# A change to a kernel

A Trainium2 kernel in raw Bass. Each change is traced through the code before it is run; then its result is given, and at the end why.

## The inputs

From the reference program:

~~~python
D_MODEL = 1024
BATCH = 1
SEQ = 256
DEPTH = 1
MLA_HEADS = 8
QK_NOPE_DIM = 64
QK_ROPE_DIM = 32
QK_HEAD_DIM = QK_NOPE_DIM + QK_ROPE_DIM
V_HEAD_DIM = 64
Q_LORA_RANK = 256
KV_LORA_RANK = 128
ROPE_THETA = 10000.0
Q_BLOCK = 128
MLA_OUT = MLA_HEADS * V_HEAD_DIM
MLA_IN = Q_LORA_RANK + KV_LORA_RANK + QK_ROPE_DIM
RWKV_HEADS = 8
RWKV_HEAD_DIM = 64
RWKV_DIM = RWKV_HEADS * RWKV_HEAD_DIM
DECAY_LORA = 64
ICLR_LORA = 64
VRES_LORA = 32
GATE_LORA = 128
RWKV_GN_EPS = 64e-5
RWKV_IN = 3 * RWKV_DIM + DECAY_LORA + ICLR_LORA + GATE_LORA
N_IN = MLA_IN + RWKV_IN
MIX_DIM = MLA_OUT + RWKV_DIM
N_EXPERTS = 32
TOP_K = 4
D_FF_EXPERT = D_MODEL
SWIGLU_LIMIT = 7.0
SWIGLU_ALPHA = 1.702
EXPERT_BLOCK = 128
DEEPNORM_ALPHA = (2 * DEPTH) ** 0.25
DEEPNORM_BETA = (8 * DEPTH) ** -0.25
LN_EPS = 1e-5
RMS_EPS = 1e-6
DEPTH_2 = 2
D_MIX = D_MODEL
HEAD_DIM = 64
FOX_WIDTH = D_MIX // 4
DIL_WIDTH = D_MIX // 4
HGRN_WIDTH = D_MIX // 2
FOX_HEADS = FOX_WIDTH // HEAD_DIM
HGRN_EXPAND = 128
def setup_inputs(seed=0):
    out = dict(first_inputs(seed))
    for name, value in second_inputs(seed + 1).items():
        if name != "x":
            out[name + "_2"] = value
    return out
def setup_inputs(seed=0):
    import zlib
    import numpy as np
    out = dict(_drawn_inputs(seed))
    spreads = {}
    factors = {'q_norm_g': 3.226,
     'kv_norm_g': 3.079,
     'mla_out_g': 2.913,
     'rwkv_w2': 4.918,
     'rwkv_a2': 3.145,
     'rwkv_k_k': 5.948,
     'rwkv_k_a': 5.257,
     'rwkv_gn_g': 4.098,
     'rwkv_gn_b': 4.517,
     'router_b': 3.451,
     'exp_b1': 7.83,
     'exp_b2': 5.177,
     'ffn1_norm_2': 4.718,
     'mix_norm_2': 4.033,
     'hgrn_lower_bounds_2': 32.443,
     'hgrn_out_norm_2': 24.764,
     'ffn2_norm_2': 5.658,
     'final_norm_2': 8.212}
    for name, (base, spread) in spreads.items():
        noise = np.random.default_rng([zlib.crc32(name.encode()), seed]).standard_normal(out[name].shape)
        drawn = base * np.exp(spread * noise) if base else spread * noise
        out[name] = jnp.asarray(drawn.astype(out[name].dtype))
    for name, factor in factors.items():
        out[name] = (out[name] * factor).astype(out[name].dtype)
    return out
~~~

## The kernel

This version passes the check below. Parts that the changes do not touch are left out, as marked.

~~~python
from contextlib import ExitStack
import numpy as np
import concourse.bass as bass
from concourse import mybir
ALU = mybir.AluOpType
ACT = mybir.ActivationFunctionType
F32 = mybir.dt.float32
F32R = mybir.dt.float32r
I32 = mybir.dt.int32
U8 = mybir.dt.uint8
AX_X = mybir.AxisListType.X
P = 128
T = 256
TT = T // P
D = 1024
DC = D // P
# ... lines 17 to 19 left out
QK = NOPE + ROPE
# ... lines 21 to 27 left out
E = 32
# ... lines 29 to 32 left out
LAYERS = 2
# ... lines 34 to 61 left out
NEG = -1.0e30
def shape_constants():
    i = np.arange(P)
    f = np.float32
    base, rwkv = {}, {}
    base["ident"] = np.eye(P)
    base["ones"] = np.ones((P, P))
    base["heads64"] = (i[:, None] // 64 == i[None] // 64)
    r = np.zeros((P, P))
# ... lines 71 to 74 left out
    base["rot_dil"] = r
    r = np.zeros((P, ROPE))
    for d in range(0, ROPE, 2):
        r[NOPE + d + 1, d] = -1
        r[NOPE + d, d + 1] = 1
    base["rot_mla"] = r
# ... lines 81 to 95 stand in the diff
    base["rev"] = np.tile(E - np.arange(E), (P, 1))
    inv = (np.float32(10000.0) ** (-np.arange(0, ROPE, 2, dtype=f) / f(ROPE))).astype(f)
    col = np.zeros((P, 1))
    col[NOPE:NOPE + ROPE, 0] = np.repeat(inv, 2)
    base["freq_mla"] = col
    inv = (np.float32(500000.0) ** (-np.arange(0, 16, 2, dtype=f) / f(16))).astype(f)
    col = np.zeros((P, 1))
# ... lines 103 to 105 left out
    base["freq_dil"] = col
    base["half_of"] = (i[:, None] // 32 % 2 == i[None] // 64)
    base["expert_of"] = (i[:, None] % 32 == np.arange(E)[None])
    same = i[:, None] // CH == i[None] // CH
# ... lines 110 to 123 left out
    at, where = 0, {}
    for name, a in parts.items():
        where[name] = (at, a.shape[1])
# ... lines 127 to 129 left out
BASE_AT, BASE_N = columns(BASE_PARTS)
RWKV_AT, RWKV_N = columns(RWKV_PARTS)
NLEV = 8
ROWS_A = [("emb_ln_g", 8), ("emb_ln_b", 8), ("ada_b", 48), ("q_norm_g", 2), ("kv_norm_g", 1), ("mla_out_g", 4),
          ("rwkv_mu", 14), ("rwkv_w0", 4), ("rwkv_a0", 4), ("rwkv_k_k", 4), ("rwkv_k_a", 4), ("rwkv_r_k", 4),
          ("rwkv_gn_g", 4), ("rwkv_gn_b", 4), ("ln1_g", 8)]
ROWS_B = [("ln1_b", 8), ("c", 8), ("ln2_g", 8), ("ln2_b", 8), ("ffn1_norm_2", 16), ("mix_norm_2", 16),
          ("hgrn_lower_bounds_2", 8), ("hgrn_out_norm_2", 8), ("ffn2_norm_2", 16), ("final_norm_2", 8)]
def row_places(rows, base):
    at, out = base, {}
# ... lines 140 to 147 left out
class Steps:
    def __init__(self, engine, sem, own):
        self.engine, self.sem, self.own, self.count = engine, sem, own, {}
    def tell(self, ins, name):
        self.count[name] = self.count.get(name, 0) + 1
        ins.then_inc(self.sem(name), 1)
    def step(self, ins, name=None):
        name = name or self.own
        self.tell(ins, name)
        self.engine.wait_ge(self.sem(name), self.count[name])
# ... lines 158 to 166 left out
    def sem(self, name):
        return self.pool[self.names.setdefault(name, len(self.names))]
# ... lines 169 to 175 left out
def build(nc, A, out, stop=None):
    with ExitStack() as ctx:
        names = {}
        def sb(name, shape, dt=F32, where=ctx):
            names[name] = names.get(name, 0) + 1
            if names[name] > 1:
                name = f"{name}_{names[name]}"
            return where.enter_context(nc.sbuf_tensor(name, shape, dt))
        xT = sb("xT", [P, DC, T])
        hT = sb("hT", [P, DC, T])
        base = sb("base", [P, BASE_N])
# ... lines 187 to 190 left out
        bank = [ctx.enter_context(nc.psum_tensor(f"bank{i}", [P, 512], F32)) for i in range(8)]
# ... lines 192 to 199 left out
        def const(name):
            at, n = BASE_AT[name]
            return base[:, at:at + n]
        ident, ones, heads64 = const("ident"), const("ones"), const("heads64")
# ... lines 204 to 207 left out
        def load_unit(sp, kind, n, src, c=None):
# ... lines 209 to 251 left out
        small = ctx.enter_context(nc.semaphore("small_weights_loaded"))
# ... lines 253 to 255 left out
        with ExitStack() as c1, Stage(nc, pool) as S:
            x_in = ps[:, 0:2 * D // T, :].rearrange("p (a c) t -> p a (c t)", a=TT)
            rows = sb("param_rows", [P, 2, P], where=c1)
# ... lines 259 to 264 left out
            h_parts = [sb(f"h_{part}", [P, DC, T], F32R, where=c1) for part in ("high", "low")]
            w_parts = [sb(f"w_{part}", [P, 3, DC, P], F32R, where=c1) for part in ("high", "low")]
# ... lines 267 to 282 left out
            def tile_low(dve, n):
                dve.wait_ge(sem("high_ready"), n + 1)
                nc.vector.tensor_tensor(w_parts[1][:, n % 3, :, :], tile_weights(n), w_parts[0][:, n % 3, :, :].bitcast(F32),
                                        ALU.subtract).then_inc(sem("low_ready"), 1)
            @S.block.sync
            def _(sp):
                sp.dma_start(rows[:, :, :], A["param_rows"].rearrange("(a p) d -> p a d", p=P)).then_inc(sem("rows_loaded"), 16)
                sp.dma_start(base[:, 0:FIRST], A["const_base"][:, 0:FIRST]).then_inc(sem("base_loaded"), 16)
                for a in range(TT):
                    sp.dma_start(x_in[:, a, :], A["x"][0][P * a:P * a + P, :]).then_inc(sem(f"x_loaded{a}"), 16)
                for n in range(ADA_THIRD):
                    load_ada(sp, 0, n)
                for n in range(IN_UNITS):
                    at = 0 if n == 0 else 416 + 256 * (n - 1)
                    load_unit(sp, "in", n, cols8(A["w_in"][0], at), DC)
                    if n == 0:
                        sp.dma_start(base[:, FIRST:BASE_N], A["const_base"][:, FIRST:BASE_N]).then_inc(small, 16)
# ... lines 300 to 302 left out
            def _(act):
                st = Steps(act, sem, "act_step")
                act.dma_start(w_kv[:, :, :], cols8(A["w_in"][0], QLORA, KVLORA + NOPE)).then_inc(sem("kv_loaded"), 16)
                act.dma_start(w_uq[:, :, :], A["w_uq"][0].rearrange("(c p) n -> p c n", p=P)).then_inc(small, 16)
                act.dma_start(w_uk[:, :], A["w_uk"][0]).then_inc(small, 16)
                act.dma_start(w_uv[:, :], A["w_uv"][0]).then_inc(small, 16)
                act.dma_start(posi[NOPE:QK, :], A["positions"].to_broadcast([ROPE, T])).then_inc(small, 16)
# ... lines 310 to 339 left out
            def _(dve):
# ... lines 341 to 365 left out
                dst, bias = mod_third(0)
# ... lines 367 to 386 left out
            def _(pe):
                pe.wait_ge(sem("base_loaded"), 16)
                pe.wait_ge(sem("rows_loaded"), 16)
                nc.tensor.transpose(bank[1][:, 0:N_B], rows[0:N_B, 1, :], ident[0:N_B, 0:N_B]).then_inc(sem("params_turned"), 1)
                nc.tensor.transpose(bank[0][:, 0:N_A], rows[0:N_A, 0, :], ident[0:N_A, 0:N_A]).then_inc(sem("params_turned"), 1)
# ... lines 392 to 420 left out
        KEYS = (P, T)
        AT_KEYS = (0, P)
        def attention(n, scale):
            def tensor(pe, S, lhs, rhs, v):
                sem = S.sem
                def scores(h):
                    if h >= 2:
                        pe.wait_ge(sem("masked"), h - 1)
# ... lines 429 to 431 left out
                def turn(h):
                    pe.wait_ge(sem("probs_scaled"), h + 1)
# ... lines 434 to 437 left out
                    ins.then_inc(sem("probs_turned"), 1)
# ... lines 439 to 453 left out
            def vector(dve, st, S, mask, dst):
# ... lines 455 to 460 left out
                    st.step(nc.vector.tensor_tensor(S.masked[:, b, :], bank[b][:, 0:3 * P], mask, ALU.add), "masked")
# ... lines 462 to 465 left out
                def divide(h):
# ... lines 467 to 469 left out
                    for a in range(TT):
                        part = S.probs[:, b, AT_KEYS[a]:AT_KEYS[a] + KEYS[a]]
                        ins = nc.vector.tensor_scalar(part, part, S.den[:, b, a:a + 1], None, ALU.mult)
                    st.tell(ins, "probs_scaled")
                def take(pair):
                    dve.wait_ge(sem("out_ready"), 2 * pair + 2)
# ... lines 476 to 485 left out
            def scalar(act, st, S):
                sem = S.sem
                def exps(h):
                    b = h % 2
                    act.wait_ge(sem("peak_ready"), h + 1)
                    if h >= 2:
                        act.wait_ge(sem("probs_turned"), h - 1)
# ... lines 493 to 498 left out
                for h in range(n):
                    act.wait_ge(sem("probs_turned"), h + 1)
# ... lines 501 to 507 left out
            S.masked = sb("masked", [P, 2, 3 * P], where=where)
            S.probs = sb("probs", [P, 2, 3 * P], where=where)
            S.turned = sb("turned", [P, 2, 3 * P], where=where)
            S.peak = sb("peak", [P, 2, TT], where=where)
            S.shift = sb("shift", [P, 2, TT], where=where)
            S.den = sb("den", [P, 2, TT], where=where)
# ... lines 514 to 522 left out
        with ExitStack() as c3, Stage(nc, pool) as S:
            sem = S.sem
            sq = sb("sq", [P, 4, T], where=c3)
            root = sb("root", [P, 2, T], where=c3)
# ... lines 527 to 530 left out
            posf = sb("posf", [QK, T], where=c3)
# ... lines 532 to 537 left out
            def _(sp):
                sp.dma_start(lora[0:64, :], A["rwkv_w2"][0]).then_inc(recurrence_in, 16)
                sp.dma_start(lora[64:128, :], A["rwkv_a2"][0]).then_inc(recurrence_in, 16)
                sp.dma_start(g2[:, :], A["rwkv_g2"][0]).then_inc(recurrence_in, 16)
                for n in range(ADA_THIRD):
                    load_ada(sp, 2, n)
                for n in range(8):
                    k = (n + 4) % 8
                    sp.wait_ge(used, UNIT[("ada2", n)] + 1)
                    sp.dma_start(ring[:, k, :], A["exp_w1"][0, 0, P * k:P * k + P, :]).then_inc(loaded[k], 16)
            @S.block.tensor
            def _(pe):
# ... lines 550 to 555 left out
                pe.wait_ge(sem("squares"), 2)
                for c in range(2):
                    nc.tensor.matmul(bank[6][:, 0:T], ones, sq[:, c, :], start=(c == 0), stop=(c == 1))
                nc.tensor.matmul(bank[7][:, 0:T], ones, sq[:, 2, :], start=True, stop=True).then_inc(sem("sums"), 1)
# ... lines 560 to 603 left out
                ins.then_inc(sem("sums"), 1)
# ... lines 605 to 609 left out
                act.wait_ge(sem("sums"), 1)
# ... lines 611 to 630 left out
                act.wait_ge(sem("sums"), 2)
                st.tell(nc.scalar.activation(root[:, 0, :], bank[6][:, 0:T], ACT.Sqrt, bias=1e-6, scale=1.0 / 512), "roots")
            @S.block.vector
            def _(dve):
# ... lines 635 to 659 left out
                dst, bias = mod_third(1)
# ... lines 661 to 672 left out
                dst, bias = mod_third(2)
# ... lines 674 to 698 left out
        with ExitStack() as c4, Stage(nc, pool) as S:
# ... lines 700 to 720 left out
                pe.wait_ge(sem("squares"), 1)
# ... lines 722 to 745 left out
            def _(act):
# ... lines 747 to 749 left out
                for m in range(HP):
                    act.wait_ge(sem("decay_ready"), m // 2 * 2 + 2)
                    ins = nc.scalar.activation(sig[:, T * m:T * m + T], bank[m // 2][:, T * (m % 2):T * (m % 2) + T], ACT.Sigmoid,
                                               bias=par("rwkv_w0", m))
                st.tell(ins, "acts_done")
                for m in range(HP):
                    act.wait_ge(sem("iclr_ready"), m // 2 * 2 + 2)
                    ins = nc.scalar.activation(iclr[:, T * m:T * m + T], bank[2 + m // 2][:, T * (m % 2):T * (m % 2) + T], ACT.Sigmoid,
                                               bias=par("rwkv_a0", m))
# ... lines 759 to 815 left out
        for half in range(2):
            with ExitStack() as c5, Stage(nc, pool) as S:
                sem = S.sem
                mats = [x.rearrange("p (s t) -> p s t", t=P) for x in ring_scratch]
                lt, a3, a2, a4, low, inv_t, inv, low_b = mats
# ... lines 821 to 848 left out
                def _(pe):
                    def token(a):
                        return slice(P * a, P * a + P)
                    for src, b0 in ((beta, 0), (kappa, 4)):
                        for h2 in range(2):
                            for hp in range(2):
                                for a in range(TT):
                                    rows = slice(64 * h2, 64 * h2 + 64)
# ... lines 857 to 859 left out
                    for h2 in range(2):
                        pe.wait_ge(sem("products_taken"), 2 * h2 + 1)
                        for hp in range(2):
                            for a in range(TT):
                                rows = slice(64 * h2, 64 * h2 + 64)
# ... lines 865 to 912 left out
                    for ph in range(2):
                        rows = slice(64 * ph, 64 * ph + 64)
# ... lines 915 to 919 left out
                    for ph in range(2):
                        rows = slice(64 * ph, 64 * ph + 64)
# ... lines 922 to 964 left out
                def _(act):
# ... lines 966 to 980 left out
                    for ph in range(2):
                        act.wait_ge(sem("m_ready"), ph + 1)
                        for h2 in range(2):
                            rows = slice(64 * h2, 64 * h2 + 64)
# ... lines 985 to 988 left out
                    for c in range(1, NCH):
                        act.wait_ge(sem("state_ready"), c)
                        for h2 in range(2):
                            rows = slice(64 * h2, 64 * h2 + 64)
# ... lines 993 to 997 left out
                def _(dve):
# ... lines 999 to 1016 left out
                    for q in range(2):
                        part = slice(4 * q, 4 * q + 4)
# ... lines 1019 to 1023 left out
                    for n, b in enumerate(LEVELS):
                        for q in range(2):
                            dve.wait_ge(sem("growth"), 2 * n + q + 1)
                            part = slice(4 * q, 4 * q + 4)
# ... lines 1028 to 1058 left out
        with ExitStack() as c6, Stage(nc, pool) as S:
# ... lines 1060 to 1067 left out
            def _(pe):
                for j in range(2):
                    nc.tensor.matmul(bank[j][:, :], heads64, flat(o[:, 2 * j:2 * j + 2, :]), start=True, stop=True).then_inc(sem("means"), 1)
                for j in range(2):
                    pe.wait_ge(sem("squares"), j + 1)
                    nc.tensor.matmul(bank[2 + j][:, :], heads64, flat(sq[:, 2 * j:2 * j + 2, :]), start=True, stop=True).then_inc(sem("vars"), 1)
            @S.block.scalar
            def _(act):
                for j in range(2):
                    act.wait_ge(sem("centered"), j + 1)
                    nc.scalar.activation(flat(sq[:, 2 * j:2 * j + 2, :]), flat(o[:, 2 * j:2 * j + 2, :]), ACT.Square).then_inc(sem("squares"), 1)
                for j in range(2):
                    act.wait_ge(sem("vars"), j + 1)
                    nc.scalar.activation(flat(sq[:, 2 * j:2 * j + 2, :]), bank[2 + j][:, :], ACT.Sqrt, bias=64e-5, scale=1.0 / 64).then_inc(sem("roots"), 1)
# ... lines 1082 to 1101 left out
        def layer_norm(S, x, g, b, root, sq, banks, after=None):
            sem = S.sem
            mean, var = bank[banks[0]][:, 0:T], bank[banks[1]][:, 0:T]
            def tensor(pe):
# ... lines 1106 to 1109 left out
                for c in range(DC):
                    if c % 4 == 0:
                        pe.wait_ge(sem("squares"), c // 4 + 1)
                    ins = nc.tensor.matmul(var, ones, sq[:, c, :], start=(c == 0), stop=(c == DC - 1))
                ins.then_inc(sem("var_ready"), 1)
            def scalar(act):
                for j in range(2):
                    act.wait_ge(sem("centered"), j + 1)
                    nc.scalar.activation(sq[:, 4 * j:4 * j + 4, :], x[:, 4 * j:4 * j + 4, :], ACT.Square).then_inc(sem("squares"), 1)
                act.wait_ge(sem("var_ready"), 1)
                nc.scalar.activation(root, var, ACT.Sqrt, bias=1e-5, scale=1.0 / D).then_inc(sem("root_ready"), 1)
                for c in range(DC):
                    act.wait_ge(sem("scaled"), c + 1)
                    nc.scalar.activation(x[:, c, :], x[:, c, :], ACT.Identity, bias=par(b, c)).then_inc(sem("normed"), 1)
# ... lines 1124 to 1140 left out
        with ExitStack() as c7, Stage(nc, pool) as S:
            sem = S.sem
            sq = sb("sq", [P, DC, T], where=c7)
            root = sb("root", [P, T], where=c7)
# ... lines 1145 to 1163 left out
            def _(pe):
# ... lines 1165 to 1194 left out
                nc.tensor.matmul(bank[5][:, 0:E], const("before"), chosen[:, 0, :], start=True, stop=True)
                nc.tensor.matmul(bank[5][:, E:2 * E], const("before"), chosen[:, 1, :], start=True, stop=False)
                nc.tensor.matmul(bank[5][:, E:2 * E], ones, chosen[:, 0, :], start=False, stop=True)
                nc.tensor.matmul(bank[5][:, 2 * E:3 * E], ones, chosen[:, 0, :], start=True, stop=False)
                nc.tensor.matmul(bank[5][:, 2 * E:3 * E], ones, chosen[:, 1, :], start=False, stop=True).then_inc(sem("ranks_ready"), 1)
# ... lines 1200 to 1212 left out
            def _(act):
                act.dma_start(w_r[:, :, :], A["router_w"][0].rearrange("(c p) e -> p c e", p=P)).then_inc(sem("router_loaded"), 16)
                act.dma_start(b_r[:, :], A["router_b"].to_broadcast([P, E])).then_inc(sem("router_loaded"), 16)
                act.dma_start(b2[:, :], A["exp_b2"][0]).then_inc(sem("router_loaded"), 16)
                for part in range(2):
                    for half in range(2):
                        at = 2 * E * part + E * half
                        act.dma_start(b1[at:at + E, :], A["exp_b1"][0, :, F_E * half:F_E * half + F_E]).then_inc(sem("b1_loaded"), 16)
# ... lines 1221 to 1227 left out
                nc.scalar.activation(work[:, :, :], work[:, :, :], ACT.Exp).then_inc(sem("exp_ready"), 1)
# ... lines 1229 to 1287 left out
        with ExitStack() as c8:
# ... lines 1289 to 1298 left out
            with nc.Fori(0, n_passes) as p, Stage(nc, pool) as S:
# ... lines 1300 to 1454 left out
                def _(dve):
# ... lines 1456 to 1514 left out
                    nc.vector.tensor_scalar(flat(rank[:, :, :]), flat(rank[:, :, :]), float(SLOTS), None, ALU.subtract)
        if stop == "experts":
            return
# ... lines 1518 to 1523 stand in the diff
        prods = sb("prods", [P, 4 * T])
# ... lines 1525 to 1531 stand in the diff
        U_FFN2 = U_OUT + WOUT_UNITS
        U_ALL = LAYERS * LAYER_UNITS
# ... lines 1534 to 1572 left out
        def split_low(dve, u, r=0):
            dve.wait_ge(high2, r * LOOP2 + (u + 1))
            nc.vector.tensor_tensor(w_bufs[1][u % BUFS], ring2[:, u % RING2, :], w_bufs[0][u % BUFS].bitcast(F32), ALU.subtract).then_inc(low2, 1)
        with ExitStack() as c9, Stage(nc, pool) as S:
            sem = S.sem
            sq = sb("sq", [P, DC, T], where=c9)
            root = sb("root", [P, T], where=c9)
            ln_pe, ln_act, ln_dve = layer_norm(S, xT, "ln2_g", "ln2_b", root[:, :], sq, (0, 1))
            @S.block.sync
            def _(sp):
# ... lines 1583 to 1590 stand in the diff
            @S.block.scalar
            def _(act):
# ... lines 1593 to 1595 left out
                ln_act(act)
                split_high(act, 1)
# ... lines 1598 to 1603 stand in the diff
                                                           ALU.mult, ALU.add), "x_ready")
                dve.wait_ge(sem("x_ready"), DC)
# ... lines 1606 to 1610 left out
        h_parts = [sb(f"h_{part}", [P, DC, T], F32R) for part in ("high", "low")]
        u_parts = [sb(f"u_{part}", [P, 2, 512], F32R) for part in ("high", "low")]
        silu = sb("silu", [P, 2, 512])
        root = sb("root", [P, T])
        r_tok = sb("r_tok", [P, TT])
        qk = sb("qk", [P, 8, T])
        vv = sb("vv", [P, 2, TT, T])
        qp = sb("qp", [P, 4, T])
        kr = sb("kr", [P, 4, T])
# ... lines 1620 to 1634 stand in the diff
        squares = hT
        tmp = silu[:, :, :].rearrange("p g (a t) -> p (g a) t", a=2)
# ... lines 1637 to 1643 stand in the diff
        pair = lambda ap: ap.rearrange("p (a t) -> p a t", a=2)
        def mix_part(part, c):
            return mix_parts[part][c // 4][:, c % 4, :]
        def phase(S, f, gain, first, flip):
            sem = S.sem
            total = bank[4 ^ flip][:, 0:T]
            def parts_high(act):
                for j in range(4):
# ... lines 1652 to 1655 left out
                    nc.scalar.activation(squares[:, 2 * j:2 * j + 2, :], xT[:, 2 * j:2 * j + 2, :], ACT.Square).then_inc(sem(f + "squares"), 1)
            def part_low(dve, c):
                dve.wait_ge(sem(f + "h_high"), c + 1)
                nc.vector.scalar_tensor_tensor(h_parts[1][:, c, :], xT[:, c, :], par(*gain(c)), h_parts[0][:, c, :].bitcast(F32),
                                               ALU.mult, ALU.subtract).then_inc(sem(f + "h_low"), 1)
            def parts_low(dve, update):
# ... lines 1662 to 1665 left out
                        part_low(dve, 2 * j - 2)
                        part_low(dve, 2 * j - 1)
# ... lines 1668 to 1678 stand in the diff
            def turn_root(dve):
                dve.wait_ge(sem(f + "root"), 1)
                nc.vector.reciprocal(root[:, :], root[:, :]).then_inc(sem(f + "rstd"), 1)
                dve.wait_ge(sem(f + "rstd"), 1)
            def first_unit(pe, u, multiply):
                for c in range(DC):
# ... lines 1685 to 1689 left out
                        pe.wait_ge(low2, u + 1)
                    multiply(1, c)
# ... lines 1692 to 1701 stand in the diff
            kind = [ffn_unit(n) for n in range(FFN_UNITS)]
            unit = {k: n for n, k in enumerate(kind)}
# ... lines 1704 to 1793 left out
            def _(dve):
# ... lines 1795 to 1798 left out
                def scale_silu(r, g):
                    dve.wait_ge(sem(f + "silu"), r * BODY + (g + 1))
                    nc.vector.tensor_tensor(pair(silu[:, g % 2, :]), pair(silu[:, g % 2, :]), two_roots, ALU.mult).then_inc(sem(f + "silu_scaled"), 1)
                def make_units(r, g):
# ... lines 1803 to 1806 left out
                    u, high, low = silu[:, g % 2, :], u_parts[0][:, g % 2, :], u_parts[1][:, g % 2, :]
                    nc.vector.tensor_tensor(u, u, bank_of("up", g)[:, :], ALU.mult).then_inc(sem(f + "u_made"), 1)
                    dve.wait_ge(sem(f + "u_made"), r * BODY + (g + 1))
                    nc.vector.tensor_copy(high, u).then_inc(sem(f + "u_high"), 1)
                    dve.wait_ge(sem(f + "u_high"), r * BODY + (g + 1))
                    nc.vector.tensor_tensor(low, u, high.bitcast(F32), ALU.subtract).then_inc(sem(f + "u_ready"), 1)
                def during(r, n):
# ... lines 1814 to 1822 left out
                    if n == 2:
                        turn_root(dve)
                        scale_gate(r, 0)
                        scale_silu(r, 0)
                        make_units(r, 0)
# ... lines 1828 to 1833 stand in the diff
                    for n in range(LOOP_AT, LOOP_AT + LOOP2):
# ... lines 1835 to 1845 left out
        TILE_OF = {"fq": 0, "fk": 2, "dq": 4, "dk": 6}
        UNIT_BANK = (0, 1, 2, 3, 2, 3, 2, 3, 2, 3, 3, 3, 2, 3)
# ... lines 1848 to 1858 stand in the diff
            out_unit = base_unit + MIX_UNITS
# ... lines 1860 to 1865 left out
            def _(gps):
                gps.wait_ge(sem(f + "total"), 1)
                nc.gpsimd.memset(at_[:, :, :, :], 0.0).then_inc(sem(f + "cleared"), 1)
            @S.block.tensor
            def _(pe):
                def multiply(n):
# ... lines 1872 to 1885 left out
                    if n == 0:
                        ins = first_unit(pe, u, one)
# ... lines 1888 to 1897 left out
                def forget(pe):
# ... lines 1899 to 1905 stand in the diff
                    nc.tensor.matmul(bk[2][:, :], const("rot_dil"), flat(qk[:, 4 + 2 * j:6 + 2 * j, :]), start=True, stop=True
                                     ).then_inc(sem(f + "partners"), 1)
                def scores(h):
                    if h == 0:
                        taken(pe, 4)
                        taken(pe, 5)
                        pe.wait_ge(sem(f + "fox_ready"), 1)
                    if h == 4:
                        pe.wait_ge(sem(f + "rotated"), 2)
                    if h >= 2:
                        pe.wait_ge(sem(f + "masked"), h - 1)
# ... lines 1917 to 1934 stand in the diff
                        taken(pe, 6)
# ... lines 1936 to 1939 left out
                    o = bk[5][64 * (h % 2):64 * (h % 2) + 64, :]
# ... lines 1941 to 1976 left out
                def hgrn_sums(j):
                    pe.wait_ge(sem(f + "o_taken"), j + 1)
                    nc.tensor.matmul(bk[7 - j][:, :], ones, flat(o_sq[:, 2 * j:2 * j + 2, :]), start=True, stop=True).then_inc(sem(f + "o_sums"), 1)
# ... lines 1980 to 2036 left out
                pe.wait_ge(sem(f + "masked"), 7)
# ... lines 2038 to 2046 left out
                pe.wait_ge(sem(f + "masked"), 8)
                out_part(3, tuple(range(DC)))
            @S.block.scalar
            def _(act):
# ... lines 2051 to 2072 left out
                def exps(h):
                    b = h % 2
                    act.wait_ge(sem(f + "peak"), h + 1)
# ... lines 2076 to 2082 stand in the diff
                    if h >= 2:
                        act.wait_ge(sem(f + "values"), h - 1)
                    st.tell(nc.scalar.activation(turned[:, h % 2, :], bk[4][:, 0:3 * P], ACT.Copy), f + "turned_taken")
                def mix_high(p):
                    act.wait_ge(sem(f + "values"), 2 * p + 2)
                    st.tell(nc.scalar.activation(mix_part(0, p), bk[5][:, 0:T], ACT.Copy), f + "mix_high")
                def take_hgrn(j):
                    act.wait_ge(sem(f + "o_ready"), j + 1)
                    nc.scalar.activation(flat(o_sq[:, 2 * j:2 * j + 2, :]), bk[7 - j][:, :], ACT.Square)
                    nc.scalar.activation(flat(o_hgrn[:, 2 * j:2 * j + 2, :]), bk[7 - j][:, :], ACT.Copy).then_inc(sem(f + "o_taken"), 1)
                def hgrn_roots(j):
                    act.wait_ge(sem(f + "o_sums"), j + 1)
                    nc.scalar.activation(flat(o_sq[:, 2 * j:2 * j + 2, :]), bk[7 - j][:, :], ACT.Sqrt, bias=1e-6, scale=1.0 / P).then_inc(sem(f + "o_roots"), 1)
# ... lines 2096 to 2137 left out
            def _(dve):
# ... lines 2139 to 2143 left out
                def take(n):
# ... lines 2145 to 2148 left out
                    dst = {"hf": fgt, "hq": qp, "hg": hg}.get(name, qk)
                    t0 = TILE_OF.get(name, 2 * j)
                    st.tell(nc.vector.tensor_tensor(dst[:, t0:t0 + 2, :], pair(bk[UNIT_BANK[n]][:, :]), two_roots, ALU.mult), f + "dve_took")
                def bounds(j):
                    dve.wait_ge(sem(f + "f_acted"), j + 1)
                    for h in (2 * j, 2 * j + 1):
                        nc.vector.tensor_scalar(fgt[:, h, :], fgt[:, h, :], one_less[:, h:h + 1], floor[:, h:h + 1], ALU.mult, ALU.add)
                        ins = nc.vector.tensor_scalar(kr[:, h, :], kr[:, h, :], one_less[:, h:h + 1], None, ALU.mult)
# ... lines 2157 to 2163 stand in the diff
                    dve.wait_ge(sem(f + "log_ready"), 1)
                    st.step(nc.vector.scalar_tensor_tensor(fz[:, 0, :], fz[:, 0, :], 0.0, fz[:, 1, :], ALU.min, ALU.subtract))
# ... lines 2166 to 2172 stand in the diff
                    st.step(nc.vector.tensor_tensor(tmp[:, 2 * j:2 * j + 2, :], pair(bk[2][:, :]), sin2, ALU.mult), f + "partner_taken")
                    st.step(nc.vector.tensor_tensor(q, q, cos2, ALU.mult))
                    st.tell(nc.vector.tensor_tensor(q, q, tmp[:, 2 * j:2 * j + 2, :], ALU.add), f + "rotated")
                def soften(h):
                    b = h % 2
# ... lines 2178 to 2192 stand in the diff
                def level(n):
                    dve.wait_ge(sem(f + "level_ready"), 2 * n + 2)
# ... lines 2195 to 2216 left out
                def take_cross():
                    dve.wait_ge(sem(f + "level_ready"), 2 * NLEV + 1)
                    dve.wait_ge(sem(f + "masked_in"), 2 * NLEV)
                    st.tell(nc.vector.tensor_copy(at_[:, :, 1, :], bk[6][:, :].rearrange("p (h t) -> p h t", h=4)), f + "at_ready")
# ... lines 2221 to 2228 left out
                                                               ALU.mult, ALU.mult), f + "hgrn_made")
                def hgrn_low(c):
# ... lines 2231 to 2242 stand in the diff
                    if n >= 3:
                        take(n - 1)
                    if n - 1 == 9:
                        rotate(0)
# ... lines 2247 to 2252 stand in the diff
                        take(1)
                        forget_logits()
                    if n == 3:
                        dve.wait_ge(sem(f + "r_turned"), 1)
                        st.tell(nc.vector.tensor_copy(r_tok[:, :], bk[4][:, T:2 * T:P]), f + "r_tok")
# ... lines 2258 to 2285 left out
            def next_update(dve, m, tell=None):
                dve.wait_ge(used2, out_unit + m + 1)
                xm = flat(xT[:, 2 * m:2 * m + 2, :])
                ins = nc.vector.tensor_tensor(xm, bk[OUT_BANK[m]][:, :], xm, ALU.add)
# ... lines 2290 to 2292 left out
        def tables(S):
            sem = S.sem
            def scalar(act):
                act.wait_ge(sem("angles_ready"), 1)
                nc.scalar.activation(rope2[:, :, :], rope2[:, :, :], ACT.Sin)
                act.wait_ge(sem("bounds_shifted"), 1)
# ... lines 2299 to 2307 stand in the diff
                st.step(nc.vector.tensor_tensor(soft[:, 2, :], raw[:, 0, :], raw[:, 1, :], ALU.max))
                st.step(nc.vector.tensor_tensor(soft[:, 0:2, :], raw, soft[:, 2:3, :].to_broadcast([P, 2, 4]), ALU.subtract), "bounds_shifted")
# ... lines 2310 to 2312 left out
                st.step(nc.vector.tensor_tensor(soft[:, 0:2, :], soft[:, 0:2, :], soft[:, 2:3, :].to_broadcast([P, 2, 4]), ALU.mult))
                st.step(nc.vector.tensor_tensor(soft[:, 3, :], soft[:, 0, :], soft[:, 1, :], ALU.add))
                st.step(nc.vector.tensor_tensor(lower[:, 0, :], soft[:, 0, :], soft[:, 0, :], ALU.subtract))
                st.step(nc.vector.tensor_tensor(lower[:, 1, :], soft[:, 3, :], soft[:, 0, :], ALU.subtract))
                st.step(nc.vector.tensor_scalar(lower[:, :, :], lower[:, :, :], 0.0, 1.0 - 1e-6, ALU.max, ALU.min))
            return scalar, vector
        for L in range(LAYERS):
            with Stage(nc, pool) as S:
# ... lines 2321 to 2323 left out
                def _(sp):
                    sp.dma_start(w_ff[:, :, :], A["w_in_2"][L, :, 768:772].rearrange("(c p) n -> p c n", p=P)).then_inc(S.sem("m_ff_loaded"), 16)
# ... lines 2326 to 2332 left out
        with ExitStack() as ce, Stage(nc, pool) as S:
# ... lines 2334 to 2338 left out
            def _(pe):
                for c in range(DC):
                    if c % 4 == 0:
                        pe.wait_ge(sem("squares"), c // 4 + 1)
# ... lines 2343 to 2351 left out
            def _(act):
                for j in range(2):
                    nc.scalar.activation(sq[:, 4 * j:4 * j + 4, :], xT[:, 4 * j:4 * j + 4, :], ACT.Square).then_inc(sem("squares"), 1)
                act.wait_ge(sem("total_ready"), 1)
                nc.scalar.activation(root[:, :], bank[0][:, 0:T], ACT.Sqrt, bias=1e-6, scale=1.0 / D).then_inc(sem("root_ready"), 1)
# ... lines 2357 to 2379 left out
def param_rows(inputs):
    rows = np.zeros((2 * P, P), np.float32)
# ... lines 2382 to 2386 left out
    return np.concatenate([np.asarray(a, np.float32) for a in parts.values()], 1)
def kernel(**inputs):
# ... lines 2389 to 2391 left out
    packed = {name for name, _ in ROWS_A + ROWS_B}
# ... lines 2393 to 2397 left out
    A = {n: nc.dram_tensor(f"in_{n}_dram", a.shape, mybir.dt.from_np(a.dtype), kind="ExternalInput").ap()
# ... lines 2399 to 2403 left out
~~~

## The check

Each version is built for the chip and then run in the instruction-level simulator with its race detector on. The run must end, and the outputs must be finite and agree with the reference within bounds. A version can fail by a data race, a semaphore race, a deadlock, NaN or inf, wrong values, a read of memory that it has not written, or a refusal by the build. The simulator fills memory that was never written with NaN and refuses most reads of bytes that still belong to an earlier tile.

## Change 1, to the kernel above

~~~diff
--- before.py
+++ after.py
@@ -81,15 +81,15 @@
     q = i[:, None, None] + P * np.arange(TT)[None, :, None]
     k = np.arange(T)[None, None, :]
     packed = lambda mask: np.concatenate([mask[:, 0, 0:P], mask[:, 1, :]], 1)
-    base["causal"] = np.where(k <= q, 0.0, NEG).reshape(P, -1)
     base["causal3"] = packed(np.where(k <= q, 0.0, NEG))
     gap = q - k
     count = (gap <= 128).astype(int) + (gap % 4 == 0) + (gap % 16 == 0)
     count = np.where(gap >= 0, count, 0)
-    base["dilated"] = np.where(count > 0, 8.0 * np.log(np.maximum(count, 1)), NEG).reshape(P, -1)
+    base["dilated3"] = packed(np.where(count > 0, 8.0 * np.log(np.maximum(count, 1)), NEG))
     sel = np.zeros((P, 4, P))
     for h in range(4):
         sel[h, h] = 1
+        sel[32 + h, h] = 1
     base["pick_head"] = sel.reshape(P, -1)
     base["before"] = (i[:, None] < i[None])
     base["slot"] = np.tile(np.arange(SLOTS), (P, 1))
@@ -1518,6 +1518,7 @@
         moe.close()
         to_experts.close()
         AHEAD = 2
+        FOX_ROWS = 36
         ring2 = sb("ring2", [P, RING2, SLOT])
         w_bufs = [[t[:, k, :] for k in range(AHEAD + 1)] for t in (sb(f"w_{part}", [P, AHEAD + 1, SLOT], F32R) for part in ("high", "low"))]
         posi2 = sb("posi2", [P, T], I32)
@@ -1525,7 +1526,7 @@
         levels = prods[:, 0:NLEV * P]
         rope2 = sb("rope2", [P, 2, T])
         lower = sb("lower", [P, 2, 4])
-        fox_bias = sb("fox_bias", [4, LAYERS])
+        fox_bias = sb("fox_bias", [FOX_ROWS, LAYERS])
         level_masks = sb("level_masks", [P, NLEV, P], U8)
         U_MIX = FFN_UNITS
         U_OUT = U_MIX + MIX_UNITS
@@ -1583,8 +1584,10 @@
                 for u in range(RING2):
                     load2(sp, u)
                 sp.dma_start(posi2[:, :], A["positions_2"].to_broadcast([P, T])).then_inc(small, 16)
-                sp.dma_start(fox_bias[:, :], A["fox_forget_bias_2"].rearrange("l h -> h l"), allow_slow_non_contiguous=True).then_inc(small, 16)
                 sp.dma_start(levels, A["const_levels"]).then_inc(small, 16)
+                sp.wait_ge(sem("bias_cleared"), 1)
+                for at in (0, 32):
+                    sp.dma_start(fox_bias[at:at + 4, :], A["fox_forget_bias_2"].rearrange("l h -> h l"), allow_slow_non_contiguous=True).then_inc(small, 16)
             @S.block.tensor
             def _(pe):
                 ln_pe(pe)
@@ -1598,6 +1601,7 @@
             @S.block.vector
             def _(dve):
                 st = Steps(dve, sem, "dve_step")
+                st.tell(nc.vector.memset(fox_bias[:, :], 0.0), "bias_cleared")
                 for m in range(DC):
                     dve.wait_ge(sem("x_scaled"), m // 4 + 1)
                     st.tell(nc.vector.scalar_tensor_tensor(xT[:, m, :], acc[:, m, :], mod[:, 40 + m:41 + m], xT[:, m, :],
@@ -1620,15 +1624,16 @@
         fgt = sb("fgt", [P, 4, T])
         hv = sb("hv", [P, TT, 512])
         hg = sb("hg", [P, 4, T])
-        fox_c = sb("fox_c", [P, T])
-        masked = sb("masked", [P, 2, TT, T])
-        probs = sb("probs", [P, 2, TT, T])
+        fox_parts = sb("fox_parts", [FOX_ROWS, T], F32R)
+        pick_fox = sb("pick_fox", [FOX_ROWS, 4, P], F32R)
+        masked = sb("masked", [P, 2, 3 * P])
+        probs = sb("probs", [P, 2, 3 * P])
         turned = sb("turned", [P, 2, 3 * P])
         peak = sb("peak", [P, 2, TT])
         shift = sb("shift", [P, 2, TT])
         den = sb("den", [P, 2, TT])
         w_ff = sb("w_ff", [P, DC, 4])
-        ff_parts = [sb(f"ff_{part}", [P, DC, 4], F32R) for part in ("high", "low")]
+        ff_parts = [sb(f"ff_{part}", [P, DC, FOX_ROWS], F32R) for part in ("high", "low")]
         one_less = sb("one_less", [P, 4])
         floor = sb("floor", [P, 4])
         soft = sb("soft", [P, 4, 4])
@@ -1637,7 +1642,7 @@
         o_sq = prods[:, :].rearrange("p (h t) -> p h t", h=4)
         o_hgrn = fgt
         at_ = hT[:, 2:8, :].rearrange("p c t -> p (c t)").rearrange("p (h b t) -> p h b t", h=4, b=3)
-        fz = masked[0:4, :, :, :].rearrange("p b a t -> p (b a) t")
+        fz = masked[0:FOX_ROWS, :, :].rearrange("p b n -> p (b n)").rearrange("p (r t) -> p r t", t=T)
         hgrn_parts = [sb(f"hgrn_{part}", [P, 4, T], F32R) for part in ("high", "low")]
         mix_parts = [[u_parts[part][:, :, :].rearrange("p g (a t) -> p (g a) t", a=2), hgrn_parts[part]] for part in range(2)]
         two_roots = root[:, :].unsqueeze(1).to_broadcast([P, 2, T])
@@ -1668,11 +1673,15 @@
                 part_low(dve, 6)
                 part_low(dve, 7)
             def add_up(pe):
-                for c in range(DC):
-                    if c % 2 == 0:
-                        pe.wait_ge(sem(f + "squares"), c // 2 + 1)
-                    ins = nc.tensor.matmul(total, ones, squares[:, c, :], start=(c == 0), stop=(c == DC - 1))
-                ins.then_inc(sem(f + "total"), 1)
+                pe.wait_ge(sem(f + "squares_added"), 3)
+                nc.tensor.matmul(total, ones, squares[:, 0, :], start=True, stop=True).then_inc(sem(f + "total"), 1)
+            def add_squares(dve):
+                dve.wait_ge(sem(f + "squares"), 4)
+                for i, n in enumerate((4, 2, 1)):
+                    if i:
+                        dve.wait_ge(sem(f + "squares_added"), i)
+                    nc.vector.tensor_tensor(squares[:, 0:n, :], squares[:, 0:n, :], squares[:, n:2 * n, :], ALU.add
+                                            ).then_inc(sem(f + "squares_added"), 1)
             def take_root(act):
                 act.wait_ge(sem(f + "total"), 1)
                 nc.scalar.activation(root[:, :], total, ACT.Sqrt, bias=1e-6, scale=1.0 / D).then_inc(sem(f + "root"), 1)
@@ -1692,10 +1701,10 @@
                     pe.wait_ge(sem(f + "h_low"), c + 1)
                     ins = multiply(2, c)
                 return ins
-            return parts_high, parts_low, add_up, take_root, turn_root, first_unit
+            return parts_high, parts_low, add_squares, add_up, take_root, turn_root, first_unit
         def ffn(S, f, L, base_unit, norm_name, first, flip, update, after, tables=None):
             sem = S.sem
-            parts_high, parts_low, add_up, take_root, turn_root, first_unit = phase(
+            parts_high, parts_low, add_squares, add_up, take_root, turn_root, first_unit = phase(
                 S, f, lambda c: (norm_name, L * DC + c), first, flip)
             G = FT // 2
             LOOP_AT, REPS = 5, 2
@@ -1828,6 +1837,8 @@
                 parts_low(dve, update)
                 for n in range(LOOP_AT):
                     during(0, n)
+                    if n == 0:
+                        add_squares(dve)
                 if tables:
                     tables[1](dve)
                 with dve.Fori(0, REPS) as r:
@@ -1848,11 +1859,8 @@
         OUT_BANK = (2, 3, 0, 1)
         def mixing(S, f, L, base_unit, flip, update):
             sem = S.sem
-            parts_high, parts_low, add_up, take_root, turn_root, first_unit = phase(
+            parts_high, parts_low, add_squares, add_up, take_root, turn_root, first_unit = phase(
                 S, f, lambda c: ("mix_norm_2", L * DC + c), False, flip)
-            causal = const("causal").rearrange("p (a k) -> p a k", a=TT)
-            dilated = const("dilated").rearrange("p (a k) -> p a k", a=TT)
-            pick_head = const("pick_head").rearrange("p (h t) -> p h t", h=4)
             bk = [bank[i ^ flip] for i in range(8)]
             on_act = [n for n, (name, _, _) in enumerate(MIX_ORDER) if name in ("fv", "dv", "hi")]
             on_dve = [n for n in range(MIX_UNITS) if n not in on_act]
@@ -1899,7 +1907,7 @@
                     pe.wait_ge(sem(f + "ff_low"), 1)
                     for k, (w, h) in enumerate(parts_of(ff_parts, h_parts)):
                         for c in range(DC):
-                            ins = nc.tensor.matmul(bk[5][0:4, 0:T], w[:, c, :], h[:, c, :], start=(k == 0 and c == 0), stop=(k == 2 and c == DC - 1))
+                            ins = nc.tensor.matmul(bk[5][0:FOX_ROWS, 0:T], w[:, c, :], h[:, c, :], start=(k == 0 and c == 0), stop=(k == 2 and c == DC - 1))
                     ins.then_inc(sem(f + "ff_ready"), 1)
                 def partner(j):
                     taken(pe, 8)
@@ -1917,18 +1925,18 @@
                     rows = slice(64 * (h % 2), 64 * (h % 2) + 64)
                     t0 = (0 if h < 4 else 4) + h // 2 % 2
                     for a in range(TT):
-                        b = bk[h % 2][:, T * a:T * a + T]
-                        ins = nc.tensor.matmul(b, qk[rows, t0, P * a:P * a + P], qk[rows, t0 + 2, :], start=True, stop=(h >= 4))
+                        b = bk[h % 2][:, AT_KEYS[a]:AT_KEYS[a] + KEYS[a]]
+                        ins = nc.tensor.matmul(b, qk[rows, t0, P * a:P * a + P], qk[rows, t0 + 2, 0:KEYS[a]], start=True, stop=(h >= 4))
                         if h < 4:
-                            ins = nc.tensor.matmul(b, pick_head[:, h, :], fox_c[:, :], start=False, stop=True)
+                            ins = nc.tensor.matmul(b, pick_fox[:, h, :], fox_parts[:, 0:KEYS[a]], start=False, stop=True)
                     ins.then_inc(sem(f + "scores"), 1)
                 def turn(h):
                     pe.wait_ge(sem(f + "probs_scaled"), h + 1)
                     if h:
                         pe.wait_ge(sem(f + "turned_taken"), h)
-                    nc.tensor.transpose(bk[4][:, 0:P], probs[:, h % 2, 0, 0:P], ident)
-                    nc.tensor.transpose(bk[4][:, P:2 * P], probs[:, h % 2, 1, 0:P], ident)
-                    nc.tensor.transpose(bk[4][:, 2 * P:3 * P], probs[:, h % 2, 1, P:T], ident).then_inc(sem(f + "probs_turned"), 1)
+                    for j in range(3):
+                        ins = nc.tensor.transpose(bk[4][:, P * j:P * j + P], probs[:, h % 2, P * j:P * j + P], ident)
+                    ins.then_inc(sem(f + "probs_turned"), 1)
                 def values(h):
                     pe.wait_ge(sem(f + "turned_taken"), h + 1)
                     if h == 0:
@@ -2076,7 +2084,8 @@
                     if h >= 2:
                         act.wait_ge(sem(f + "probs_turned"), h - 1)
                     for a in range(TT):
-                        st.tell(nc.scalar.activation(probs[:, b, a, :], masked[:, b, a, :], ACT.Exp, bias=shift[:, b, a:a + 1],
+                        at = slice(AT_KEYS[a], AT_KEYS[a] + KEYS[a])
+                        st.tell(nc.scalar.activation(probs[:, b, at], masked[:, b, at], ACT.Exp, bias=shift[:, b, a:a + 1],
                                                      scale=0.125, accum_out=den[:, b, a:a + 1]), f + "probs")
                 def take_turned(h):
                     act.wait_ge(sem(f + "probs_turned"), h + 1)
@@ -2157,7 +2166,7 @@
                     st.step(ins, f + "bounded")
                 def forget_logits():
                     dve.wait_ge(sem(f + "ff_ready"), 1)
-                    st.step(nc.vector.tensor_tensor(fz[:, 0, :], bk[5][0:4, 0:T], root[0:4, :], ALU.mult))
+                    st.step(nc.vector.tensor_tensor(fz[:, 0, :], bk[5][0:FOX_ROWS, 0:T], root[0:FOX_ROWS, :], ALU.mult))
                     st.step(nc.vector.tensor_scalar(fz[:, 0, :], fz[:, 0, :], fox_bias[:, L:L + 1], None, ALU.add))
                     st.tell(nc.vector.scalar_tensor_tensor(fz[:, 1, :], fz[:, 0, :], -1.0, fz[:, 0, :], ALU.mult, ALU.min), f + "minus_abs")
                 def forget_sums():
@@ -2166,7 +2175,9 @@
                     nc.vector.memset(fz[:, 2, :], 1.0)
                     st.step(nc.vector.memset(fz[:, 1, 0:1], 0.0))
                     st.step(nc.vector.tensor_tensor_scan(fz[:, 1, :], fz[:, 2, :], fz[:, 0, :], 0.0, ALU.mult, ALU.add))
-                    st.tell(nc.vector.tensor_scalar(fox_c[0:4, :], fz[:, 1, :], -8.0, None, ALU.mult), f + "fox_ready")
+                    st.step(nc.vector.tensor_scalar(fz[:, 0, :], fz[:, 1, :], -8.0, None, ALU.mult))
+                    st.step(nc.vector.tensor_copy(fox_parts[:, :], fz[:, 0, :]))
+                    st.tell(nc.vector.tensor_tensor(fox_parts[32:36, :], fz[32:36, 0, :], fox_parts[32:36, :].bitcast(F32), ALU.subtract), f + "fox_ready")
                 def rotate(j):
                     q = qk[:, 4 + 2 * j:6 + 2 * j, :]
                     dve.wait_ge(sem(f + "partners"), j + 1)
@@ -2178,15 +2189,19 @@
                     dve.wait_ge(sem(f + "scores"), h + 1)
                     if h >= 2:
                         dve.wait_ge(sem(f + "probs"), 2 * (h - 1))
-                    st.step(nc.vector.tensor_tensor(masked[:, b, :, :], pair(bk[b][:, :]), causal if h < 4 else dilated, ALU.add), f + "masked")
-                    st.step(nc.vector.tensor_reduce(peak[:, b, :], masked[:, b, :, :], AX_X, ALU.max))
+                    st.step(nc.vector.tensor_tensor(masked[:, b, :], bk[b][:, 0:3 * P], const("causal3" if h < 4 else "dilated3"), ALU.add), f + "masked")
+                    for a in range(TT):
+                        ins = nc.vector.tensor_reduce(peak[:, b, a:a + 1], masked[:, b, AT_KEYS[a]:AT_KEYS[a] + KEYS[a]], AX_X, ALU.max)
+                    st.step(ins)
                     st.tell(nc.vector.tensor_scalar(shift[:, b, :], peak[:, b, :], -0.125, None, ALU.mult), f + "peak")
                 def scale(h):
                     b = h % 2
                     dve.wait_ge(sem(f + "probs"), 2 * h + 2)
                     st.step(nc.vector.reciprocal(den[:, b, :], den[:, b, :]))
-                    nc.vector.tensor_scalar(probs[:, b, 0, 0:P], probs[:, b, 0, 0:P], den[:, b, 0:1], None, ALU.mult)
-                    st.tell(nc.vector.tensor_scalar(probs[:, b, 1, :], probs[:, b, 1, :], den[:, b, 1:2], None, ALU.mult), f + "probs_scaled")
+                    for a in range(TT):
+                        part = probs[:, b, AT_KEYS[a]:AT_KEYS[a] + KEYS[a]]
+                        ins = nc.vector.tensor_scalar(part, part, den[:, b, a:a + 1], None, ALU.mult)
+                    st.tell(ins, f + "probs_scaled")
                 def mix_low(p):
                     dve.wait_ge(sem(f + "mix_high"), p + 1)
                     st.tell(nc.vector.tensor_tensor(mix_part(1, p), bk[5][:, 0:T], mix_part(0, p).bitcast(F32), ALU.subtract), f + "mix_low")
@@ -2231,12 +2246,15 @@
                     dve.wait_ge(sem(f + "hgrn_high"), c + 1)
                     st.tell(nc.vector.tensor_tensor(mix_part(1, 4 + c), o_hgrn[:, c, :], mix_part(0, 4 + c).bitcast(F32), ALU.subtract), f + "hgrn_low")
                 dve.wait_ge(sem(f + "ff_loaded"), 16)
-                st.step(nc.vector.tensor_copy(ff_parts[0][:, :, :], w_ff[:, :, :]))
-                st.tell(nc.vector.tensor_tensor(ff_parts[1][:, :, :], w_ff[:, :, :], ff_parts[0][:, :, :].bitcast(F32), ALU.subtract), f + "ff_low")
+                for at in (0, 32):
+                    ins = nc.vector.tensor_copy(ff_parts[0][:, :, at:at + 4], w_ff[:, :, :])
+                st.step(ins)
+                for at in (0, 32):
+                    ins = nc.vector.tensor_tensor(ff_parts[1][:, :, at:at + 4], w_ff[:, :, :], ff_parts[0][:, :, at:at + 4].bitcast(F32), ALU.subtract)
+                st.tell(ins, f + "ff_low")
                 parts_low(dve, update)
                 nc.vector.tensor_scalar(one_less[:, :], lower[:, L, :], -1.0, 1.0, ALU.mult, ALU.add)
                 nc.vector.tensor_scalar(floor[:, :], lower[:, L, :], LB_FLOOR, None, ALU.max)
-                st.step(nc.vector.memset(fox_c[:, :], 0.0))
                 for n in range(MIX_UNITS):
                     if n - 1 in SCORED:
                         soften(SCORED[n - 1])
@@ -2247,6 +2265,8 @@
                     if n - 1 == 10:
                         rotate(1)
                     split_low(dve, base_unit + n + AHEAD)
+                    if n == 0:
+                        add_squares(dve)
                     if n == 2:
                         turn_root(dve)
                         take(0)
@@ -2299,9 +2319,14 @@
                 nc.scalar.activation(soft[:, 0:2, :], soft[:, 0:2, :], ACT.Exp).then_inc(sem("bounds_exp"), 1)
             def vector(dve):
                 st = Steps(dve, sem, "table_step")
-                dve.wait_ge(small, 16 * 8)
-                posf, angle, turns = masked[:, 0, 0, :], masked[:, 0, 1, :], masked[:, 1, 0, :]
+                dve.wait_ge(small, 16 * 9)
+                scratch = masked[:, :, :].rearrange("p b n -> p (b n)")
+                posf, angle, turns = scratch[:, 0:T], scratch[:, T:2 * T], scratch[:, 2 * T:3 * T]
                 nc.vector.tensor_copy(flat(level_masks[:, :, :]), levels)
+                nc.vector.tensor_copy(pick_fox[:, :, :], const("pick_head")[0:FOX_ROWS, :].rearrange("p (h t) -> p h t", h=4))
+                for part in ff_parts:
+                    ins = nc.vector.tensor_scalar(part[:, :, :], const("ones")[:, 0:DC].unsqueeze(2).to_broadcast([P, DC, FOX_ROWS]), 0.0, None, ALU.mult)
+                st.step(ins)
                 st.step(nc.vector.tensor_copy(posf, posi2[:, :]))
                 rope_tables(dve, st, posf, const("freq_dil"), angle, turns, rope2[:, 0, :], rope2[:, 1, :])
                 raw = par("hgrn_lower_bounds_2", 0, 8).rearrange("p (l c) -> p l c", l=LAYERS)
~~~

### Trace

1. Hunks in order.
- Constants: `causal` and `dilated` go, `dilated3` (384 columns) comes, `pick_head` gains rows 32..35.
- `FOX_ROWS = 36`; `fox_bias` becomes [36, 2].
- SP in c9: two bias DMAs on `small` behind `bias_cleared`; DVE memsets `fox_bias`.
- Allocations: `fox_parts` [36, 256] and `pick_fox` [36, 4, 128] F32R; `masked`, `probs` [128, 2, 384]; `ff_parts` [128, 8, 36]; `fz` re-viewed.
- `add_up` becomes one matmul; `add_squares` folds `squares` on DVE with `squares_added`; called in `ffn` and `mixing` at n == 0.
- `forget` writes `bk[5][0:36]`; `scores`, `turn`, `exps`, `soften`, `scale` use the packed layout.
- `forget_logits`, `forget_sums` cover 36 rows; the `fox_c` memset goes.
- `ff_parts` filled at columns 0 and 32.
- `tables`: wait 128 becomes 144; `pick_fox` copied; `ff_parts` zeroed.

2. `small` count. Printed increments: one `const_base` DMA, four ACT DMAs, then `posi2`, `levels` and the bias: 8 before, matching `16 * 8`. Two bias DMAs make 9, and 144 is the full count, met by no partial set.

3. `fox_bias`. Can the memset overwrite the DMA data? `sp.wait_ge(sem("bias_cleared"), 1)` precedes both DMAs, and the memset is DVE's first c9 instruction, so no cycle forms. Rows 0..3 and 32..35 are disjoint; rows 4..31 hold 0. DVE reads it after the 144 wait.

4. `fz` shape. `masked` holds 768 columns, so `fz` has r = 0..2; the printed uses are 0, 1, 2. The ACT lines raising `log_ready` are left out. `scratch` slices end at 768.

5. `ff_parts`. Columns 4..31 are written by the zeroing `tensor_scalar` (ones × 0.0), followed by `st.step(ins)`. `tables` runs inside an `ffn`; the stage call lines are left out, but `mixing` reads `lower` from `tables`, which places it earlier on DVE. The copies touch columns 0..3 and 32..35, `st.step(ins)` separates them from the subtracts, and `ff_low` rides on the last subtract. PE waits `ff_low` ≥ 1. Output rows 0..3 equal rows 32..35, rows 4..31 are 0.

6. Fox values. Rows 4..31: logit 0, min(0,0) − log term, finite cumulative sum; `pick_fox` is zero there. After the copy, rows 0..3 hold the F32R high part; the subtract leaves value − high in rows 32..35. Both SBUF inputs start at partition 32, the same quadrant. `pick_fox[:, h, :]` has ones at rows h and 32 + h, so the matmul adds high + low. Each instruction of the chain is stepped; `scores(0)` waits `fox_ready` ≥ 1. The removed memset carried only its own step.

7. `scores`. a = 0: columns 0..127, keys 0..127; a = 1: columns 128..383, keys 0..255. This matches `packed`. For h < 4 the order is start, accumulate, start, accumulate. The Trainium skill, "PSUM — Partial Sum Buffer", states that a first matmul clears bits, not data, over the bank; the a = 0 group is finished before the second start, so its sum stays. The accumulating matmul uses 36 rows from partition 0, while odd h uses rows 64..127 for its partner: is that a row-tile conflict in one bank? The skill page warns against different row tiles writing one bank at once. Before the change the partner was a full 128-row matmul, which overlaps every row group; now, for h = 1 and 3, rows 64..127 and rows 0..35 (a tile of at most 64 rows) are disjoint row tiles. Both write `b`, the same bytes of `bk[1]`, all 128 partitions.

8. Is anything between them? The printed loop is `ins = nc.tensor.matmul(b, qk[rows, ...], ..., start=True, stop=(h >= 4))` and at once `nc.tensor.matmul(b, pick_fox[:, h, :], fox_parts[:, 0:KEYS[a]], start=False, stop=True)`; only the last carries `then_inc`, and no wait stands between. The Trainium skill, "TensorE: Matmul & The Clock Gate", says matmuls in distinct row groups run concurrently, starting about 4 ns apart, though they start and end in order. The PSUM page measured two writes from different row tiles of one tiling mode into one bank × quadrant as a collision error. For h = 1: tile at row 64 (K = 64), tile at row 0 (K = 36), row 64, row 0: three unguarded switches in `bk[1]`. For h = 0 and 2 both start at row 0 and share row groups, so they serialise. For h = 4..7 each head keeps one row tile, and `bk[h % 2]` separates even from odd. The conflict stands for h = 1 and h = 3 on every schedule.

9. `add_squares`. ACT raises `squares` four times; DVE waits 4. Folds: 0:4 += 4:8, wait 1; 0:2 += 2:4, wait 2; 0:1 += 1:2, count 3. PE waits 3 and sums `squares[:, 0, :]` over partitions, the same total. `gps.wait_ge(sem(f + "total"), 1)` clears `at_` (`hT[:, 2:8]`) after that matmul, hence after all DVE reads. Deadlock? In `mixing`, DVE at n = 0 runs `split_low(base_unit + 2)` and then `add_squares`; `turn_root` comes at n = 2, after `split_low` at n = 1, 2. Where PE calls `add_up` and what `split_low`'s `high2` wait depends on are left out; the printed lines show no cycle. In `ffn` the call also precedes `turn_root` at n = 2, outside the `Fori`.

10. Softmax. `soften` adds 384 columns, steps, reduces into two disjoint `peak` columns, steps on the last. `exps` tells `probs` twice per head; `scale(h)` waits 2h + 2 (2 for h = 0, 16 for h = 7) and `soften(h)` waits 2(h − 1). `turn` transposes three 128-blocks in the old order into `bk[4][:, 0:384]`. `soften(0)` overwrites `fz` only after `scores` ≥ 1, itself behind `fox_ready`. `dilated3` keeps gap 0 unmasked, so every row has a finite peak.

11. Space. Freed per partition: `masked` and `probs` 1024 bytes each, `base` (512 + 512 − 384) × 4 = 2560; `fox_c` is replaced at equal size. Added: `pick_fox` 2048, `ff_parts` 2 × 1024. Net −512 bytes.

12. Operands. A 36-column F32R stationary into PSUM partition 0, and an F32R accumulate onto an fp32 group: the Trainium skill does not say whether these are refused. The broadcast input has a zero step on its last dimension, an element step inside the partition, which is legal addressing.

13. Weighing. Counts, first writes and values close. The fault of step 8 is structural: shrinking K from 128 to 36 makes back-to-back matmuls from disjoint row tiles write one PSUM bank without a wait, first at `scores(1)` of layer 0. A refusal over step 12 would come earlier but rests on nothing printed. A pass remains likely if the detector counts in-order PE writes as ordered. The forecast is a PSUM bank conflict, reported as a data race.

Verdict before the run: it fails with a data race (chance of passing: 40 in 100).

### Result

The version failed with a data race.

~~~text
PsumBankConflict: PSUM bank conflict (core 0): PE WRITE(bank1) and the earlier PE WRITE(bank1) both use PSUM bank 1, partitions 0-31, and nothing orders them: the earlier instruction is PE instruction #5523 and engine PE is only synchronized with PE instructions through #5463. PSUM collision: two Tensor Engine matmuls from different row tiles (stationary operands at SBUF partitions 64 and 0, tiling mode 64x128) write the same PSUM bank quadrant (partitions 0-127 and 0-127) without ordering. The PE array runs different row tiles of one tiling mode concurrently; on trn2 this is NRT error 1004 (PSUM_COLLISION) at 4 or more fp32 columns per matmul and silently wrong sums at 1-2 columns.
Prior Instruction I-6890 :  PE Matmult out=[dt.float32@bank1_set:[[512, 128], [1, 128]]] in=[dt.float32@qk_set+131584:[[2048, 64], [1, 128]], dt.float32@qk_set+131072:[[2048, 64], [1, 128]]] start_tensor_calc=True stop_tensor_calc=False tile_size=(64, 128) tile_position=(64, 0) 
Current Instruction I-6891 :  PE Matmult out=[dt.float32@bank1_set:[[512, 128], [1, 128]]] in=[dt.float32r@fox_parts_set:[[256, 36], [1, 128]], dt.float32r@pick_fox_set+128:[[512, 36], [1, 128]]] start_tensor_calc=False stop_tensor_calc=True tile_size=(64, 128) tile_position=(0, 0) 
~~~

## Trying a fix

Steps 7 and 8 found it. The prior matmul is the `qk` product of head 1, tile (64, 128) at row 64; the current one is the 36-row `pick_fox` product at row 0, both in bank 1. Zero-padding the latter to 128 rows restores the whole-array tile.

~~~diff
--- before.py
+++ after.py
@@ -1625,6 +1625,6 @@
         hv = sb("hv", [P, TT, 512])
         hg = sb("hg", [P, 4, T])
-        fox_parts = sb("fox_parts", [FOX_ROWS, T], F32R)
-        pick_fox = sb("pick_fox", [FOX_ROWS, 4, P], F32R)
+        fox_parts = sb("fox_parts", [P, T], F32R)
+        pick_fox = sb("pick_fox", [P, 4, P], F32R)
         masked = sb("masked", [P, 2, 3 * P])
         probs = sb("probs", [P, 2, 3 * P])
@@ -2177,5 +2177,5 @@
                     st.step(nc.vector.tensor_tensor_scan(fz[:, 1, :], fz[:, 2, :], fz[:, 0, :], 0.0, ALU.mult, ALU.add))
                     st.step(nc.vector.tensor_scalar(fz[:, 0, :], fz[:, 1, :], -8.0, None, ALU.mult))
-                    st.step(nc.vector.tensor_copy(fox_parts[:, :], fz[:, 0, :]))
+                    st.step(nc.vector.tensor_copy(fox_parts[0:FOX_ROWS, :], fz[:, 0, :]))
                     st.tell(nc.vector.tensor_tensor(fox_parts[32:36, :], fz[32:36, 0, :], fox_parts[32:36, :].bitcast(F32), ALU.subtract), f + "fox_ready")
                 def rotate(j):
@@ -2324,5 +2324,6 @@
                 posf, angle, turns = scratch[:, 0:T], scratch[:, T:2 * T], scratch[:, 2 * T:3 * T]
                 nc.vector.tensor_copy(flat(level_masks[:, :, :]), levels)
-                nc.vector.tensor_copy(pick_fox[:, :, :], const("pick_head")[0:FOX_ROWS, :].rearrange("p (h t) -> p h t", h=4))
+                nc.vector.tensor_copy(pick_fox[:, :, :], const("pick_head").rearrange("p (h t) -> p h t", h=4))
+                nc.vector.tensor_scalar(fox_parts[:, :], const("ones")[:, 0:1].to_broadcast([P, T]), 0.0, None, ALU.mult)
                 for part in ff_parts:
                     ins = nc.vector.tensor_scalar(part[:, :, :], const("ones")[:, 0:DC].unsqueeze(2).to_broadcast([P, DC, FOX_ROWS]), 0.0, None, ALU.mult)
~~~

Both bias operands now span 128 partitions, so no 64-row tile remains for the `pick_fox` matmul, as before the change. Rows 36 to 127 are zero in both and are written before `fox_ready`; later copies touch only the first 36 rows. Column bytes per partition and semaphore counts stay the same. The new risks are the broadcast zeroing and a later fault that the stop at head 1 hid; a pass is likelier. Chance of passing: 85 in 100.

The patched version passed the check.

The pass confirms that the 128-row operands remove the conflict, and that no later fault hid behind it in the check; the patched version was not run on a chip. It cures the fault, since the `pick_fox` matmul is no longer a 64-row tile, and adds no wait. It gives up the 36-row contraction of that one matmul; the rest of the change stays. The same lines serve h = 3, so no other printed place needs mending.

## Why change 1 failed

The rule is in the message and in the Trainium skill, "PSUM — Partial Sum Buffer": different row tiles of one tiling mode run concurrently and must not write one bank quadrant without ordering. Before the change `pick_head[:, h, :]` and `fox_c[:, :]` spanned 128 partitions, so that matmul overlapped every row group.

A chip would be harmed: that page measured error 1004 at 4 or more fp32 columns, and these matmuls write 128 or 256 (this kernel not run on a chip).

The trace in hindsight. Steps 7 and 8 decided it. Two clauses of step 6 are overstated. It says each instruction of the chain is stepped, but `nc.vector.memset(fz[:, 2, :], 1.0)` has no step of its own and is covered by the step on the memset after it. The patched version keeps both lines. It also says that the removed memset of `fox_c` carried only its own step, but that step stood behind the unstepped writes of `one_less` and `floor` and covered them too. Both versions leave those writes to later waits; the calls of `bounds`, which reads `one_less` and `floor`, are left out, and the patched version passed. Step 7's tile of at most 64 rows for K = 36 is confirmed by `tile_size=(64, 128)`. Step 13's doubt that in-order PE writes might count as ordered is settled: they do not across different row tiles of one tiling mode that write one bank quadrant. Step 12's doubts are settled for the build: the failing version was built, and the patched version keeps the 36-column `ff_parts` and the F32R accumulate. Steps 4, 5 and 9 rested on left-out lines; the patched version passes with `add_squares` and `fz` unchanged. The failing run stopped at h = 1, so it never showed the conflict at h = 3. No second fault showed.

To carry over. When a change shrinks a matmul's contraction from 128 partitions to 64 or fewer, work out its row tile and compare it with the neighbouring PE matmuls that write the same PSUM bank quadrant. Different row tiles of one tiling mode must not write one bank quadrant without ordering: a wait or an explicit drain between them, separate banks, the same row tile for both matmuls, or full 128-row operands for one of them each cures the pair.
